# A change to a kernel

A Trainium2 kernel in raw Bass. Each change is traced through the code before it is run; then its result is given, and at the end why.

## The inputs

From the reference program:

~~~python
D_MODEL = 1024
BATCH = 1
SEQ = 256
DEPTH = 1
DEC_BATCH = 8
DEC_SEQ = 4
PAST_LEN = 256
PAGE_SIZE = 128
HEAD_DIM = 64
DSA_GROUPS = ((128, 1), (512, 4), (2048, 16))
DSA_HEADS = 4
DSA_BLOCK = 128
MOBA_HEADS = 4
MOBA_BLOCK = 256
MOBA_TOPK = 3
MOBA_Q_CHUNK = 64
ROT_DIM = HEAD_DIM // 4
ROPE_THETA = 500000.0
D_FF = -(-8 * D_MODEL // (3 * 256)) * 256
N_DSA_GROUPS = len(DSA_GROUPS)
DSA_WIDTH = N_DSA_GROUPS * DSA_HEADS * HEAD_DIM
DSA_OUT = DSA_HEADS * HEAD_DIM
MOBA_WIDTH = MOBA_HEADS * HEAD_DIM
W_IN_SPLITS = [DSA_WIDTH, 2 * DSA_WIDTH, 3 * DSA_WIDTH, 3 * DSA_WIDTH + MOBA_WIDTH,
               3 * DSA_WIDTH + 2 * MOBA_WIDTH, 3 * DSA_WIDTH + 3 * MOBA_WIDTH,
               3 * DSA_WIDTH + 3 * MOBA_WIDTH + D_MODEL]
W_IN_COLS = 3 * DSA_WIDTH + 3 * MOBA_WIDTH + 2 * D_MODEL
LN_EPS = 1e-5
ALPHA = (2 * DEPTH) ** 0.25
BETA = (8 * DEPTH) ** -0.25
kernel_name = "dilated_moba_gated_deepnorm_decoder_step"
_drawn_inputs = setup_inputs
def setup_inputs(seed: int = 0) -> dict:
    key = jax.random.key(seed)
    ks = jax.random.split(key, 24)
    f32 = jnp.float32
    nrm = lambda k, shape, s: jax.random.normal(k, shape, f32) * s
    n_pages = PAST_LEN // PAGE_SIZE
    n_used = DEC_BATCH * n_pages
    n_phys = n_used + max(1, n_used // 4)
    page_table = jax.random.permutation(ks[0], n_phys)[:n_used].reshape(DEC_BATCH, n_pages).astype(jnp.int32)
    lw = [min(w, PAST_LEN) for w, _ in DSA_GROUPS]
    return {
        'x_prompt': nrm(ks[1], (BATCH, SEQ, D_MODEL), 1.0),
        'x_sample': nrm(ks[2], (DEC_BATCH, DEC_SEQ, D_MODEL), 1.0),
        'cache_kv_a0': nrm(ks[3], (DEPTH, DEC_BATCH, lw[0], 2, DSA_HEADS, HEAD_DIM), 1.0),
        'cache_kv_a1': nrm(ks[4], (DEPTH, DEC_BATCH, lw[1], 2, DSA_HEADS, HEAD_DIM), 1.0),
        'cache_kv_a2': nrm(ks[5], (DEPTH, DEC_BATCH, lw[2], 2, DSA_HEADS, HEAD_DIM), 1.0),
        'cache_kv_b': nrm(ks[6], (DEPTH, n_phys, PAGE_SIZE, 2, MOBA_HEADS, HEAD_DIM), 1.0),
        'page_table': page_table,
        'c_prompt': nrm(ks[7], (BATCH, D_MODEL), 1.0),
        'c_sample': nrm(ks[8], (DEC_BATCH, D_MODEL), 1.0),
        'w_ada': nrm(ks[9], (DEPTH, D_MODEL, 6 * D_MODEL), 0.5 * D_MODEL ** -0.5),
        'b_ada': nrm(ks[10], (DEPTH, 6 * D_MODEL), 0.02),
        'w_in': nrm(ks[11], (DEPTH, D_MODEL, W_IN_COLS), D_MODEL ** -0.5),
        'w_pa': nrm(ks[12], (DEPTH, DSA_OUT, D_MODEL), DSA_OUT ** -0.5),
        'w_pb': nrm(ks[13], (DEPTH, MOBA_WIDTH, D_MODEL), MOBA_WIDTH ** -0.5),
        'w_o': nrm(ks[14], (DEPTH, D_MODEL, D_MODEL), BETA * D_MODEL ** -0.5),
        'ln1_g': 1.0 + nrm(ks[15], (DEPTH, D_MODEL), 0.02),
        'ln1_b': nrm(ks[16], (DEPTH, D_MODEL), 0.02),
        'w_up': nrm(ks[17], (DEPTH, D_MODEL, 2 * D_FF), D_MODEL ** -0.5),
        'w_down': nrm(ks[18], (DEPTH, D_FF, D_MODEL), BETA * D_FF ** -0.5),
        'ln2_g': 1.0 + nrm(ks[19], (DEPTH, D_MODEL), 0.02),
        'ln2_b': nrm(ks[20], (DEPTH, D_MODEL), 0.02),
    }
def setup_inputs(seed=0):
    import zlib
    import numpy as np
    out = dict(_drawn_inputs(seed))
    spreads = {}
    factors = {'cache_kv_b': 6.395, 'ln1_g': 7.707, 'ln1_b': 7.771, 'ln2_g': 8.014, 'ln2_b': 8.339}
    for name, (base, spread) in spreads.items():
        noise = np.random.default_rng([zlib.crc32(name.encode()), seed]).standard_normal(out[name].shape)
        drawn = base * np.exp(spread * noise) if base else spread * noise
        out[name] = __import__('jax').numpy.asarray(drawn.astype(out[name].dtype))
    for name, factor in factors.items():
        out[name] = (out[name] * factor).astype(out[name].dtype)
    return out
~~~

## The kernel

This version passes the check below. Parts that the changes do not touch are left out, as marked.

~~~python
import math
from contextlib import ExitStack
import concourse.bass as bass
from concourse import mybir
from concourse.alu_op_type import AluOpType as ALU
F32 = mybir.dt.float32
F32R = mybir.dt.float32r
ACT = mybir.ActivationFunctionType
D = 1024
KT = D // 128
PROMPT = 256
DEC_B, DEC_T = 8, 4
SAMPLE = DEC_B * DEC_T
# ... lines 14 to 17 left out
E = 64
ROT = E // 4
THETA = 500000.0
D_FF = -(-8 * D // (3 * 256)) * 256
FT = D_FF // 128
# ... lines 23 to 27 left out
SCALE = E ** -0.5
# ... lines 29 to 42 left out
def ropetables():
# ... lines 44 to 49 left out
    for base in (0, E):
# ... lines 51 to 55 left out
def prompt_mask(tile, group):
    import numpy as np
    q = tile * 128 + np.arange(128)[:, None]
    k = np.arange((tile + 1) * 128)[None, :]
    off = q - k
    ok = off >= 0
    if group < 3:
        ok = ok & (off <= WIN[group]) & (off % DIL[group] == 0)
    return np.where(ok, 0.0, NEG).astype(np.float32)
def row_of(r):
    return r // 32 + 4 * (r % 32 // 16), r % 16 // 4, r % 4
def sample_mask():
    import numpy as np
    b, _, t = row_of(np.arange(128))
    m = np.full((128, 832), NEG, np.float32)
    new_b, new_t = np.arange(SAMPLE) // DEC_T, np.arange(SAMPLE) % DEC_T
    def put(at, ok):
        m[:, at:at + ok.shape[1]] = np.where(ok, 0.0, NEG)
    put(0, np.arange(128)[None, :] >= t[:, None])
    put(160, np.arange(256)[None, :] % 4 == t[:, None])
    put(448, np.arange(64)[None, :] % 4 == t[:, None])
    put(544, np.ones((128, 256), bool))
    own = new_b[None, :] == b[:, None]
    put(128, own & (new_t[None, :] <= t[:, None]))
    put(416, own & (new_t[None, :] == t[:, None]))
    put(512, own & (new_t[None, :] == t[:, None]))
    put(800, own & (new_t[None, :] <= t[:, None]))
    return m
C_ID, C_ONE, C_ADA = 0, 128, 256
C_COS = C_ADA + 16
C_SIN = C_COS + TOK
C_MS = C_SIN + TOK
C_MA1 = C_MS + 832
C_MA0 = C_MA1 + 768
C_MB1 = C_MA0 + 384
C_MB0 = C_MB1 + 256
C_EPS = C_MB0 + 128
C_SELM = C_EPS + 1
C_SEL = C_SELM + 8
C_END = C_SEL + SAMPLE
def constants():
    import numpy as np
    c = np.zeros((128, C_END), np.float32)
    c[:, C_ID:C_ID + 128] = np.eye(128)
    c[:, C_ONE:C_ONE + 128] = 1.0 / D
    c[:, C_ADA:C_ADA + 9] = (np.arange(128) % 32)[:, None] == np.arange(9)[None, :]
    c[:, C_COS:C_COS + TOK], c[:, C_SIN:C_SIN + TOK] = ropetables()
    c[:, C_MS:C_MS + 832] = sample_mask()
    for g in range(3):
        c[:, C_MA1 + 256 * g:C_MA1 + 256 * (g + 1)] = prompt_mask(1, g)
        c[:, C_MA0 + 128 * g:C_MA0 + 128 * (g + 1)] = prompt_mask(0, g)
    c[:, C_MB1:C_MB1 + 256] = prompt_mask(1, 3)
    c[:, C_MB0:C_MB0 + 128] = prompt_mask(0, 3)
    c[:, C_EPS] = EPS
    b, h, t = row_of(np.arange(128))
    c[:, C_SELM:C_SELM + 8] = (b // 4 * 4 + h)[:, None] == np.arange(8)[None, :]
    c[:, C_SEL:C_SEL + SAMPLE] = (b * DEC_T + t)[:, None] == np.arange(SAMPLE)[None, :]
    return c
S_PIECES = [(0, 128), (160, 128), (288, 128), (448, 64), (544, 128), (672, 128), (128, 32), (416, 32), (512, 32), (800, 32)]
KEY_COLS = [(0, 128, 2, 0), (128, 256, 2, 160), (384, 64, 3, 0), (448, 256, 3, 96)]
NEW_AT = [(2, 128), (2, 416), (3, 64), (3, 352)]
V_PLACE = [(0, 2), (1, 2), (4, 0), (5, 0), (6, 0), (0, 3), (1, 3), (4, 1)]
SWAP = [(i + ROT // 2) % ROT if i < ROT else i for i in range(32)]
KV_LOADS = 3 + N_PAGES
KV_PLACES = 7
N_POOL_STORES = 8
def block_at(t, blk):
    if isinstance(blk, int):
        return t[:, blk, :]
    return t[:, bass.ds(blk, 1), :].rearrange("p a t -> p (a t)")
ADA_FIRST = (0, 4, 1, 5, 2, 6, 3, 7)
def ada_chunk(n):
    if n < MIX0:
        return ADA_FIRST[n]
    if n < GATE0:
        return N_ADA0 + (n - MIX0) // 2 if (n - MIX0) % 2 else None
    if ADA1 <= n < WO0:
        return 20 + n - ADA1
    if ADA2 <= n < ADA2 + 2:
        return 22 + n - ADA2
# ... lines 136 to 141 left out
N_ADA_BEFORE = [sum(ada_chunk(m) is not None for m in range(n)) for n in range(DOWN0 + 13)]
H_MIX, H_GATE, H_PAB, H_WO, H_UP, H_DOWN, H_END = (FIRST_HALF[n] for n in (MIX0, GATE0, PAB0, WO0, UP_FIRST, DOWN0, DOWN0 + 12))
MIX_N = 12
ROPED = (0, 1, 2, 3, 4, 5, 9, 10)
class Count:
    def __init__(self, sem):
        self.sem, self.n = sem, 0
    def up(self, ins):
        ins.then_inc(self.sem, 1)
        self.n = self.n + 1
def q_blk(g, hp):
    return 2 * g + hp if g < 3 else 18 + hp
def k_blk(g, hp):
    return 6 + 2 * g + hp if g < 3 else 20 + hp
def v_blk(g, hp):
    return 12 + 2 * g + hp if g < 3 else 22 + hp
def gate_slot(g):
    return 24 + g if g < 8 else ([12, 13, 14, 15, 16, 17, 22, 23])[g - 8]
UNITS = [(0, t, (h,)) for t in (1, 0) for h in range(4)] + [(1, t, (h, h + 1)) for t in (1, 0) for h in (0, 2)]
N_UNITS = len(UNITS)
def rows_before(u):
    return sum(len(heads) for _, _, heads in UNITS[:u])
def keys_of(u):
    br, t, _ = UNITS[u]
# ... lines 166 to 171 stand in the diff
    ctx = ExitStack()
    base = nc.sbuf_base if isinstance(nc.sbuf_base, int) else 0
    at = [(base + 63) // 64 * 64]
    def sb(name, shape, dt=F32, offset=None):
        size = 4
        for n in shape[1:]:
            size *= n
        if offset is None:
            offset = at[0]
            at[0] += (size + 31) // 32 * 32
        return nc.alloc_sbuf_tensor_at(name, list(shape), dt, offset=offset), offset
    xT, _ = sb("xT", [128, KT, TOK])
    act_hi, _ = sb("act_hi", [128, KT, TOK], F32R)
    act_lo, _ = sb("act_lo", [128, KT, TOK], F32R)
    raw, _ = sb("raw", [128, RAW, 2048])
    w_hi, _ = sb("w_hi", [128, SPLIT, 1024], F32R)
    w_lo, _ = sb("w_lo", [128, SPLIT, 1024], F32R)
    cst, _ = sb("cst", [128, C_END])
    qkvg, o_qkvg = sb("qkvg", [128, 32, TOK])
    kvin, _ = sb("kvin", [128, 2, 6, 256])
    kT, o_kT = sb("kT", [128, 1664])
    qz, o_qz = sb("qz", [128, 4, 2, 4, 48])
    tok, o_tok = sb("tok", [128, 3, 2, 1024])
    tmp, o_tmp = sb("tmp", [128, 3840])
    o_tokens, o_otok = sb("o_tokens", [128, 2, 2, 256])
    q_rows, _ = sb("q_rows", [128, 4, 2, 128], F32, o_otok)
    mod, _ = sb("mod", [128, 48, 9])
    rowbuf, _ = sb("rowbuf", [128, 3, 256])
    mod_t, _ = sb("mod_t", [128, 8, 9])
    c_z, _ = sb("c_z", [128, KT, 32])
    small, _ = sb("small", [128, 128])
    rows, _ = sb("rows", [64, 128])
    pages, _ = sb("pages", [1, DEC_B * N_PAGES], mybir.dt.int32)
    x_tok, _ = sb("x_tok", [128, 3, D], F32, o_tok)
    s_msk, _ = sb("s_msk", [128, 832], F32, o_tmp)
    s_prb, _ = sb("s_prb", [128, 832], F32, o_tmp + 832 * 4)
    s_prbT, _ = sb("s_prbT", [128, 10, 128], F32, o_qz)
    kc_a, _ = sb("kc_a", [128, 2, 704], F32, o_kT)
    kc_b, _ = sb("kc_b", [128, 2, 704], F32, o_tmp)
    newk, _ = sb("newk", [128, 2, 4, SAMPLE], F32, o_kT + 2 * 704 * 4)
    assert 2 * 704 + 2 * 4 * SAMPLE <= 1664
    msk, _ = sb("msk", [128, 768], F32, o_tmp)
    prb, _ = sb("prb", [128, 2, 768], F32, o_tmp + 768 * 4)
    prbT, _ = sb("prbT", [128, 2, 768], F32, o_tmp + 3 * 768 * 4)
    oT_hi, _ = sb("oT_hi", [128, 4, TOK], F32R, o_kT)
    oT_lo, _ = sb("oT_lo", [128, 4, TOK], F32R, o_qz)
    assert 4 * TOK <= 2 * 832 and 4 * TOK <= 4 * 2 * 4 * 48
    f_hi, _ = sb("f_hi", [128, FT, TOK], F32R, o_qkvg)
    f_lo, _ = sb("f_lo", [128, FT, TOK], F32R, o_qkvg + FT * TOK * 4)
    assert o_qkvg + 2 * FT * TOK * 4 <= o_tok
    ln_rows, _ = sb("ln_rows", [128, 2, D], F32, o_tok)
    y_tok, _ = sb("y_tok", [128, 3, D], F32, o_tok + 2 * D * 4)
    silu_t, _ = sb("silu_t", [128, 2, TOK], F32, o_tmp)
    f_t, _ = sb("f_t", [128, 2, TOK], F32, o_tmp + 2 * TOK * 4)
    rstd, _ = sb("rstd", [128, TOK], F32, o_tmp + 4 * TOK * 4)
    h_t, _ = sb("h_t", [128, 2, TOK], F32, o_tmp + 5 * TOK * 4)
    k_early, _ = sb("k_early", [128, 6, 256], F32, o_qkvg + 24 * TOK * 4)
    k_late, _ = sb("k_late", [128, 6, 256], F32, o_tmp + 3 * 768 * 4)
    v_more, _ = sb("v_more", [128, 6, 256], F32, o_kT)
    o_masked, _ = sb("o_masked", [128, 2, 512], F32, o_qkvg + 8 * TOK * 4)
    gated, _ = sb("gated", [128, 4, TOK], F32, o_tmp)
    shift, _ = sb("shift", [128, TOK], F32, o_tmp)
    off_mean, _ = sb("off_mean", [128, TOK], F32, o_tmp + TOK * 4)
    off_sq, _ = sb("off_sq", [128, TOK], F32, o_tmp + 2 * TOK * 4)
    h2_t, _ = sb("h2_t", [128, KT, TOK], F32, o_qkvg + 16 * TOK * 4)
    rope_t, _ = sb("rope_t", [128, 2, TOK], F32, o_tmp)
    ctok, _ = sb("ctok", [9, D], F32, o_tmp)
    lnp, _ = sb("lnp", [128, 80])
    st6, _ = sb("st6", [128, 3, 4, 6])
# ... lines 241 to 243 left out
    psum = nc.alloc_psum_tensor("psum", [128, 8, 512], F32)
    def sem(name):
        return nc.alloc_semaphore(name)
# ... lines 247 to 256 left out
    x_ready_act, x_ready_dve = sem("x_ready_act"), sem("x_ready_dve")
    rows_ready = sem("rows_ready")
    ada_row, ada_turned, ada_mod = sem("ada_row"), sem("ada_turned"), sem("ada_mod")
    h_ready, h_hi, h_lo = sem("h_ready"), sem("h_hi"), sem("h_lo")
    evicted, sin_done, cos_done, roped = sem("evicted"), sem("sin_done"), sem("cos_done"), sem("roped")
    x_scaled = sem("x_scaled")
    qz_zero, qz_ready = sem("qz_zero"), sem("qz_ready")
    tok_turned, v_tok, k_tok = sem("tok_turned"), sem("v_tok"), sem("k_tok")
    kt_turned, kt_x, kt_y, scored_s = sem("kt_turned"), sem("kt_x"), sem("kt_y"), sem("scored_s")
    max_s, exp_s, prob_s = sem("max_s"), sem("exp_s"), sem("prob_s")
    probT_turned, probT_s, pv_s = sem("probT_turned"), sem("probT_s"), sem("pv_s")
    scored, maxed, exped, turned, prbT_a, prbT_b, pv_done, o_ready = (sem(n) for n in (
        "scored", "maxed", "exped", "turned", "prbT_a", "prbT_b", "pv_done", "o_ready"))
    oT_turned, oT_h, oT_l = sem("oT_turned"), sem("oT_h"), sem("oT_l")
    gate_ready = sem("gate_ready")
    pab_done, gated_ready, merged, merged_hi, merged_lo = (sem(n) for n in (
        "pab_done", "gated_ready", "merged", "merged_hi", "merged_lo"))
    z_ready, shift_done, shift_ready, shifted, squared = (sem(n) for n in (
        "z_ready", "shift_done", "shift_ready", "shifted", "squared"))
    sums_done, off_ready, var_ready, std_ready, rstd_ready = (sem(n) for n in (
        "sums_done", "off_ready", "var_ready", "std_ready", "rstd_ready"))
    centred = sem("centred")
    centred_s, h2s_ready, pool_step, x1_scaled = (sem(n) for n in ("centred_s", "h2s_ready", "pool_step", "x1_scaled"))
    x1_ready, h2_ready, h2_hi, h2_lo = (sem(n) for n in ("x1_ready", "h2_ready", "h2_hi", "h2_lo"))
    silu_ready, f_ready, f_hi_ready, f_lo_ready = sem("silu_ready"), sem("f_ready"), sem("f_hi_ready"), sem("f_lo_ready")
    down_done, z2_ready, z2_turned = sem("down_done"), sem("z2_ready"), sem("z2_turned")
    masks_in, new_keys = sem("masks_in"), sem("new_keys")
    z2_kept, y_scaled, y_gained, y_done_pool = sem("z2_kept"), sem("y_scaled"), sem("y_gained"), sem("y_done_pool")
    var2, std2, rs2, y_norm, y_done = sem("var2"), sem("std2"), sem("rs2"), sem("y_norm"), sem("y_done")
    dve_link = Count(sem("dve_link"))
    sp_past = sem("sp_past")
    def raw_need(n, slot):
        extra = sum(1 for m in (PAB0, PAB0 + 1) if m % RAW == slot and n >= m)
        return 16 * (n // RAW + 1 + extra)
    UP_PAIRS = 3
    UP_TRIPS = PAIRS // UP_PAIRS
    w_in_v = w_in.rearrange("(k p) n -> p k n", p=128)
    w_ada_v = w_ada.rearrange("(k p) n -> p k n", p=128)
    w_o_v = w_o.rearrange("(k p) n -> p k n", p=128)
    w_up_v = w_up.rearrange("(k p) n -> p k n", p=128)
    w_pa_v = w_pa.rearrange("(k p) n -> p k n", p=128)
    w_pb_v = w_pb.rearrange("(k p) n -> p k n", p=128)
    w_down_v = w_down.rearrange("(k p) n -> p k n", p=128)
    def raw8(slot):
        return raw[:, slot, :].rearrange("p (k n) -> p k n", k=8)
    def raw_half(n_static_slot, hh, by_rows):
        if by_rows:
            return raw[:, n_static_slot, 1024 * hh:1024 * hh + 1024]
        return raw8(n_static_slot)[:, :, 128 * hh:128 * hh + 128]
    def kv_place(b, kind):
        return (b % 4, b // 4) if kind == 0 else V_PLACE[b]
    def kv_tiles(b, kind, tile, n=1):
        place, _ = kv_place(b, kind)
        if place < 5:
# ... lines 311 to 323 left out
    def split_hi(act, nb, slot4, rslot, hh, need, by_rows=False):
# ... lines 325 to 330 left out
        nc.scalar.activation(part(w_hi, slot4, by_rows), raw_half(rslot, hh, by_rows), ACT.Copy).then_inc(hi_ready, 1)
# ... lines 332 to 364 left out
    def _(sp):
# ... lines 366 to 368 left out
        def free_slot(n):
# ... lines 370 to 372 left out
            elif m >= 0:
                sp.wait_ge(lo_ready, FIRST_HALF[m + 1])
        def load(n, slot, src, dst):
            free_slot(n)
            sp.dma_start(dst, src).then_inc(raw_in[slot], 16)
# ... lines 378 to 389 left out
        def load_kv(b, kind):
# ... lines 391 to 393 left out
            src = cache_a[2][b, :, kind, :].rearrange("(g r) c -> g r c", r=16)[:, 0:4, :]
            sp.dma_start(kv_tiles(b, kind, 5)[0:64, 0, :], src).then_inc(s, 16)
# ... lines 396 to 399 left out
        def load_static(n):
            if ada_chunk(n) is not None:
                load_ada(n)
            elif n < PAB0:
                col = 3072 + 256 * (n - GATE0)
                load(n, n % RAW, w_in_v[:, :, col:col + 256], raw8(n % RAW))
            elif n < WO0:
# ... lines 407 to 410 left out
            elif n < UP_FIRST:
# ... lines 412 to 417 left out
        for n in range(MIX0, GATE0):
# ... lines 419 to 425 left out
            elif ada_chunk(n) is None:
# ... lines 427 to 468 left out
        for n in range(DOWN0, DOWN0 + 12):
            c, hcol = (n - DOWN0) % 6, (n - DOWN0) // 6
            nk = min(4, FT - 4 * c)
            dst = raw[:, n % RAW, 0:512 * nk].rearrange("p (k n) -> p k n", k=nk)
            load(n, n % RAW, w_down_v[:, 4 * c:4 * c + nk, 512 * hcol:512 * hcol + 512], dst)
        def store_prompt(t, c0, done):
            sp.wait_ge(done, t + 1)
            sp.dma_start(y_prompt[0, 128 * t:128 * t + 128, c0:c0 + 512], y_tok[:, t, c0:c0 + 512]).then_inc(y_stored, 16)
# ... lines 477 to 486 left out
    def mm3(out, hi_l, lo_l, hi_r, lo_r, start, stop):
        nc.tensor.matmul(out, hi_l, hi_r, start=start, stop=False, skip_group_check=True)
        nc.tensor.matmul(out, hi_l, lo_r, start=False, stop=False, skip_group_check=True)
        return nc.tensor.matmul(out, lo_l, hi_r, start=False, stop=stop, skip_group_check=True)
    def unit_mm(pe, nb, slot, bank, rhs_ready=None, before=0):
# ... lines 492 to 500 left out
    def ada_mm(pe, n):
        i, slot, bank = N_ADA_BEFORE[n], n % RAW, ada_bank(N_ADA_BEFORE[n])
# ... lines 503 to 505 left out
        for k in range(KT):
            q = 32 * (k % 4)
            mm = nc.tensor.matmul(psum[q:q + 32, bank, 0:256], c_z[:, k, :], raw8(slot)[:, k, :], start=(k < 4), stop=(k >= 4),
                                  skip_group_check=True)
        mm.then_inc(ada_used, 1)
    def ada_turn(pe, i):
        pe.wait_ge(ada_row, i + 1)
        for hh in range(2):
            mm = nc.tensor.matmul(psum[:, ada_bank(i), 256 + 9 * hh:256 + 9 * hh + 9], rowbuf[:, i % 3, 128 * hh:128 * hh + 128],
                                  cst[:, C_ADA:C_ADA + 9], start=True, stop=True, skip_group_check=True)
# ... lines 516 to 519 left out
    def _(pe):
# ... lines 521 to 557 left out
        for j in range(8):
# ... lines 559 to 562 left out
            for kind in range(2):
# ... lines 564 to 568 left out
                else:
                    pe.wait_ge(roped, k_blk(g, hp) + 1 if g < 3 else 15 + hp)
                    if j >= 2:
                        pe.wait_ge(k_tok, j - 1)
                blk = (v_blk if kind == 0 else k_blk)(g, hp)
                for t in range(2):
                    nc.tensor.transpose(psum[:, bank, 128 * t:128 * t + 128], qkvg[:, blk, 128 * t:128 * t + 128], ident)
                nc.tensor.transpose(psum[0:SAMPLE, bank, 256:384], qkvg[:, blk, PROMPT:TOK], ident).then_inc(tok_turned, 1)
# ... lines 577 to 579 left out
        def keys_turn(i):
# ... lines 581 to 588 left out
            for n, (tile, nr, _) in enumerate(kv_pieces()):
# ... lines 590 to 594 left out
        def sample_scores(quad):
# ... lines 596 to 600 left out
            for g, (c0, n, bank, o0) in enumerate(KEY_COLS):
                for q in range(4):
                    mm = nc.tensor.matmul(psum[32 * q:32 * q + 32, bank, o0:o0 + n], qz[:, g, hp, q, 16 * half:16 * half + 32],
                                          keys_at(q)[:, c0:c0 + n], start=(quad == 0 and g in (0, 2)), stop=(quad == 3),
                                          skip_group_check=True)
            mm.then_inc(scored_s, 1)
        def new_scores():
            pe.wait_ge(new_keys, 24)
            for g, (bank, o0) in enumerate(NEW_AT):
                for hp in range(2):
                    nc.tensor.matmul(psum[:, bank, o0:o0 + SAMPLE], q_rows[:, g, hp, :], newk[:, hp, g, :], start=False, stop=(hp == 1),
                                     skip_group_check=True)
        for i in range(6):
            keys_turn(i)
        sample_scores(0)
        keys_turn(6)
        keys_turn(7)
        unit_mm(pe, H_GATE, 0, 0)
        sample_scores(1)
        for i in range(8, 14):
            keys_turn(i)
        sample_scores(2)
        keys_turn(14)
        keys_turn(15)
        new_scores()
        sample_scores(3)
# ... lines 627 to 633 stand in the diff
        def sample_values(half):
            if half == 1:
                pe.wait_ge(masked_s, 1)
            for g in range(4):
                nc.tensor.matmul(psum[:, 7, 256 * (g // 3):256 * (g // 3) + 256], s_prbT[0:SAMPLE, 6 + g, :],
                                 tok[0:SAMPLE, 2, 1, 256 * g:256 * g + 256], start=(g == 0), stop=False,
                                 skip_group_check=True)
            for q in range(4):
                place, before = kv_place(4 * half + q, 1)
                pe.wait_ge(kv_in[place], 16 * KV_LOADS * (before + 1))
            for n, (tile, nr, br) in enumerate(((0, 128, 0), (1, 128, 0), (2, 128, 0), (5, 64, 0), (3, 128, 1), (4, 128, 1))):
                for q in range(4):
                    mm = nc.tensor.matmul(psum[32 * q:32 * q + 32, 7, 256 * br:256 * br + 256],
# ... lines 647 to 665 stand in the diff
            if u == 0:
                pe.wait_ge(probT_s, 2)
            else:
# ... lines 669 to 675 stand in the diff
            br, t, heads = UNITS[u]
            pe.wait_ge(prbT_a, u + 1)
            pe.wait_ge(prbT_b, min(u + 1, 4))
            if u >= 1:
                pe.wait_ge(o_ready, u)
            groups, n = (0, 1, 2) if br == 0 else (3,), 0
            for i, h in enumerate(heads):
                for g in groups:
                    for kb in range(t + 1):
                        mm = nc.tensor.matmul(psum[:, 6, E * i:E * i + E], prbT[:, u % 2, 128 * n:128 * n + 128],
                                              tok[:, kb, 1, 256 * g + E * h:256 * g + E * h + E],
                                              start=(g == groups[0] and kb == 0), stop=(g == groups[-1] and kb == t),
                                              skip_group_check=True)
                        n += 1
            mm.then_inc(pv_done, 1)
        def outputs_turn(br):
            for f in range(2):
                for t in range(2):
                    mm = nc.tensor.transpose(psum[:, 3 - br, 256 * f + 128 * t:256 * f + 128 * t + 128],
                                             o_tokens[:, t, br, 128 * f:128 * f + 128], ident)
            mm.then_inc(oT_turned, 1)
        for s in range(16):
            u = 24 + s
            if s >= 1:
                pe.wait_ge(acc_free[s % 2], u // 2)
# ... lines 701 to 708 stand in the diff
                prompt_values(s - 4)
            if s in (8, 13):
                sample_values(s // 13)
            if s == 14:
                pe.wait_ge(o_ready, 8)
                pe.wait_ge(maxed, 16)
                outputs_turn(0)
        pe.wait_ge(masked_s, 2)
        for f in range(4):
            for half in range(2):
                mm = nc.tensor.matmul(psum[:, 7, SAMPLE * f:SAMPLE * f + SAMPLE], o_masked[:, half, 128 * f:128 * f + 128],
                                      cst[:, C_SEL:C_SEL + SAMPLE], start=(f == 0 and half == 0), stop=(half == 1),
                                      skip_group_check=True)
        mm.then_inc(sel_done, 1)
        ada_mm(pe, ADA1)
        pe.wait_ge(o_ready, N_UNITS)
        outputs_turn(1)
        ada_mm(pe, ADA1 + 1)
        ada_turn(pe, 20)
        for h in range(4):
            nb = H_PAB + h
            pe.wait_ge(lo_ready, nb + 1)
            if h == 0:
# ... lines 732 to 748 left out
        def ones_mm(bank, src, m, first, last):
            return nc.tensor.matmul(psum[:, bank, 0:TOK], ones, src[:, m, :], start=first, stop=last)
        def sums(n):
# ... lines 752 to 754 left out
            mm = ones_mm(6, qkvg[:, 8:16, :], m, n == 0, n == KT - 1)
# ... lines 756 to 796 left out
        def up_pair(j, second=False):
            for q in range(4):
# ... lines 799 to 801 left out
                elif q < 2:
# ... lines 803 to 823 left out
        def down_mm(hcol, kk, m):
# ... lines 825 to 832 left out
            elif kk == FT - 2:
# ... lines 834 to 856 left out
    def _(act):
# ... lines 858 to 860 left out
        def ada_rows(i):
            act.wait_ge(ada_used, i + 1)
            nc.scalar.activation(rowbuf[:, i % 3, :], psum[:, ada_bank(i), 0:256], ACT.Copy).then_inc(ada_row, 1)
        def h_leading(k):
            act.wait_ge(h_ready, k + 1)
            nc.scalar.activation(act_hi[:, k, :], qkvg[:, k, :], ACT.Copy).then_inc(h_hi, 1)
        for i in range(N_ADA0):
            ada_rows(i)
            if i == 4:
                for j in range(2):
                    act.wait_ge(turned_x, j + 1)
                    nc.scalar.activation(xT[:, 4 * j:4 * j + 4, 0:128], psum[:, 1 + j, :].rearrange("p (k c) -> p k c", c=128),
                                         ACT.Copy).then_inc(x_ready_act, 1)
# ... lines 874 to 881 left out
        for c in range(MIX_N):
            for hh in range(2):
# ... lines 884 to 886 left out
                if c in ROPED:
                    act.wait_ge(half_used, nb + 1)
                    nc.scalar.activation(qkvg[:, 2 * c + hh, :], psum[:, hh, 0:TOK], ACT.Copy).then_inc(evicted, 1)
# ... lines 890 to 893 left out
        for j in range(8):
            act.wait_ge(tok_turned, 2 * j + 1)
            bank = 2 * (1 - j % 2)
            nc.scalar.activation(tok[:, 0:2, 1, 128 * j:128 * j + 128],
                                 psum[:, bank, 0:256].rearrange("p (t c) -> p t c", t=2), ACT.Copy)
            nc.scalar.activation(tok[0:SAMPLE, 2, 1, 128 * j:128 * j + 128], psum[0:SAMPLE, bank, 256:384],
                                 ACT.Copy).then_inc(v_tok, 1)
        for i in range(16):
            act.wait_ge(kt_turned, i + 1)
            if i >= 4:
                act.wait_ge(scored_s, i // 4)
            nc.scalar.activation(keys_at(i % 4)[:, 0:384], psum[:, 4 + 2 * (i % 2), 0:384], ACT.Copy).then_inc(kt_x, 1)
            if i in (5, 7):
                hi_static(act, H_GATE + i // 2)
        for br, (c0, c1) in enumerate(((0, 544), (544, 832))):
            act.wait_ge(max_s, br + 1)
            nc.scalar.activation(s_prb[:, c0:c1], s_msk[:, c0:c1], ACT.Exp, bias=small[:, 4 + br:5 + br], scale=SCALE,
                                 accum_out=small[:, 6 + br:7 + br]).then_inc(exp_s, 1)
        def softmax_exp(u):
            if u >= 2:
                act.wait_ge(turned, u - 1)
            if u == 0:
                act.wait_ge(probT_turned, 3)
            for i in range(len(UNITS[u][2])):
                r, n = rows_before(u) + i, keys_of(u)
                act.wait_ge(maxed, r + 1)
                nc.scalar.activation(prb[:, u % 2, i * n:i * n + n], msk[:, i * n:i * n + n], ACT.Exp,
                                     bias=small[:, 16 + r:17 + r], scale=SCALE, accum_out=small[:, 32 + r:33 + r]).then_inc(exped, 1)
        def prbT_copy(u):
            act.wait_ge(turned, u + 1)
# ... lines 924 to 930 stand in the diff
            if s >= 14:
                act.wait_ge(acc_free[s % 2], (24 + s) // 2)
            act.wait_ge(half_used, H_GATE + s + 1)
            if s == 8:
                act.wait_ge(tok_turned, 16)
            nc.scalar.activation(qkvg[:, gate_slot(s), :], psum[:, s % 2, 0:TOK], ACT.Copy).then_inc(acc_free[s % 2], 1)
            hi_static(act, H_GATE + s + AHEAD)
            if s == 2:
# ... lines 939 to 945 stand in the diff
            if 2 <= s < N_UNITS + 2:
                softmax_exp(s - 2)
            if 3 <= s < N_UNITS + 3:
                prbT_copy(s - 3)
            if s == 14:
                sigmoids(24, 28)
            if s == 15:
                sigmoids(28, 32)
        def oT_leading(br):
            act.wait_ge(oT_turned, br + 1)
            nc.scalar.activation(oT_hi[:, 2 * br:2 * br + 2, 0:PROMPT], psum[:, 3 - br, :].rearrange("p (k c) -> p k c", c=PROMPT),
                                 ACT.Copy).then_inc(oT_h, 1)
        oT_leading(0)
        act.wait_ge(sel_done, 1)
        nc.scalar.activation(oT_hi[:, :, PROMPT:TOK], psum[:, 7, 0:4 * SAMPLE].rearrange("p (k c) -> p k c", c=SAMPLE),
                             ACT.Copy).then_inc(oT_h, 1)
        ada_rows(20)
        oT_leading(1)
        act.wait_ge(acc_free[0], 20)
        act.wait_ge(acc_free[1], 20)
        sigmoids(12, 16)
        sigmoids(16, 18)
        sigmoids(22, 24)
        ada_rows(21)
        for h in range(4):
            hi_static(act, H_PAB + h + AHEAD)
            if h % 2 == 1:
                for m in range(2 * h - 2, 2 * h + 2):
                    act.wait_ge(merged, m + 1)
                    nc.scalar.activation(act_hi[:, m, :], qkvg[:, m, :], ACT.Copy).then_inc(merged_hi, 1)
        def square(m, ready, value):
            act.wait_ge(ready, value)
            nc.scalar.activation(qkvg[:, 8 + m, :], xT[:, m, :], ACT.Square).then_inc(squared, 1)
        for m in range(KT):
            if m < AHEAD:
                hi_static(act, H_WO + m + AHEAD)
            if m == SHIFT_BLOCKS:
                act.wait_ge(shift_done, 1)
                nc.scalar.activation(shift[:], psum[:, 2, 0:TOK], ACT.Copy, scale=float(KT // SHIFT_BLOCKS)).then_inc(shift_ready, 1)
# ... lines 985 to 998 left out
        nc.scalar.activation(small[:, 70:71], cst[:, C_EPS:C_EPS + 1], ACT.Sqrt)
        act.wait_ge(sums_done, 1)
        nc.scalar.activation(off_sq[:], psum[:, 3, 0:TOK], ACT.Square).then_inc(off_ready, 1)
        nc.scalar.activation(off_mean[:], psum[:, 3, 0:TOK], ACT.Copy).then_inc(off_ready, 1)
        act.wait_ge(var_ready, 1)
        nc.scalar.activation(rstd[:], off_sq[:], ACT.Sqrt, bias=cst[:, C_EPS:C_EPS + 1]).then_inc(std_ready, 1)
# ... lines 1005 to 1010 left out
        def h2_sample_leading(part_n, k0, k1):
            act.wait_ge(h2s_ready, part_n)
            nc.scalar.activation(act_hi[:, k0:k1, PROMPT:TOK], h2_t[:, k0:k1, PROMPT:TOK], ACT.Copy).then_inc(h2_hi, 1)
# ... lines 1014 to 1020 left out
        def up_pair(j, k, i):
            for q in range(4):
# ... lines 1023 to 1033 left out
                if q >= 2:
                    fi = j * 2 + (q - 2)
                    act.wait_ge(f_ready, fi + 1)
                    nc.scalar.activation(block_at(f_hi, fi), f_t[:, q - 2, :], ACT.Copy).then_inc(f_hi_ready, 1)
# ... lines 1038 to 1052 left out
        for t in range(3):
            nt = 128 if t < 2 else SAMPLE
            act.wait_ge(z2_turned, 10 + t)
            nc.scalar.activation(y_tok[0:nt, t, 0:512], psum[0:nt, t, :], ACT.Copy).then_inc(z2_kept, 1)
        nc.scalar.activation(small[:, 70:71], cst[:, C_EPS:C_EPS + 1], ACT.Sqrt)
        for t in range(3):
            nt = 128 if t < 2 else SAMPLE
            act.wait_ge(var2, t + 1)
            nc.scalar.activation(small[0:nt, 60 + t:61 + t], small[0:nt, 51 + 2 * t:52 + 2 * t], ACT.Sqrt,
                                 bias=cst[0:nt, C_EPS:C_EPS + 1]).then_inc(std2, 1)
# ... lines 1063 to 1067 left out
    def _(dve):
        V = nc.vector
# ... lines 1070 to 1083 left out
        def modulate_samples(dst, src, k, sh, sc):
            by_b = lambda i: mod[:, 8 * i + k:8 * i + k + 2, 1:9].unsqueeze(3).broadcast_to([128, 2, DEC_B, DEC_T])
            d4 = dst[:, k:k + 2, PROMPT:TOK].rearrange("p k (b t) -> p k b t", t=DEC_T)
            s4 = src[:, k:k + 2, PROMPT:TOK].rearrange("p k (b t) -> p k b t", t=DEC_T)
            link(V.tensor_tensor(d4, s4, by_b(sc), ALU.mult))
            link(V.tensor_tensor(d4, d4, by_b(sh), ALU.add))
        def modulate_prompt(dst, src, m, sh, sc, done):
            V.tensor_scalar(dst[:, m, 0:PROMPT], src[:, m, 0:PROMPT], mod[:, 8 * sc + m, 0:1], mod[:, 8 * sh + m, 0:1],
                            ALU.mult, ALU.add).then_inc(done, 1)
        def rest_of(src, m, leading, done):
            dve.wait_ge(leading, m + 1)
            V.tensor_tensor(act_lo[:, m, :], src[:, m, :], act_hi[:, m, :].bitcast(F32), ALU.subtract).then_inc(done, 1)
        def modulate_pair(p):
            dve.wait_ge(ada_mod, 2 * p + 2)
            modulate_samples(qkvg, xT, 2 * p, 0, 1)
            modulate_prompt(qkvg, xT, 2 * p, 0, 1, h_ready)
            modulate_prompt(qkvg, xT, 2 * p + 1, 0, 1, h_ready)
        for i in range(N_ADA0):
# ... lines 1102 to 1115 left out
            if i == 6:
                for k in range(6):
                    rest_of(qkvg, k, h_hi, h_lo)
        modulate_pair(3)
        lo_static(dve, H_MIX)
        rest_of(qkvg, 6, h_hi, h_lo)
        rest_of(qkvg, 7, h_hi, h_lo)
# ... lines 1123 to 1129 left out
        def rope_last(blk, ru, hh):
            dve.wait_ge(sin_done, ru + 1)
            dve.wait_ge(cos_done, ru + 1)
            V.tensor_tensor(block_at(qkvg, blk), block_at(qkvg, blk), rope_t[:, hh, :], ALU.add).then_inc(roped, 1)
        dve.wait_ge(tables_in, 16)
        for c in range(MIX_N):
            ru = 2 * ROPED.index(c) if c in ROPED else None
            for hh in range(2):
# ... lines 1138 to 1140 left out
                else:
                    dve.wait_ge(half_used, nb + 1)
                    V.tensor_copy(qkvg[:, 2 * c + hh, :], psum[:, hh, 0:TOK]).then_inc(acc_free[hh], 1)
# ... lines 1144 to 1160 left out
        for g in range(4):
            for hp in range(2):
                for h2 in range(2):
                    dst = qz[E * h2:E * h2 + E, g, hp, :, :].rearrange("p q (s c) -> p q s c", c=16)
                    dst = dst[:, :, 0:3:2, 8 * hp + 4 * h2:8 * hp + 4 * h2 + 4]
                    src = qkvg[E * h2:E * h2 + E, q_blk(g, hp), PROMPT:TOK].rearrange("p (s q t) -> p q s t", s=2, t=4)
                    ins = V.tensor_copy(dst, src)
        ins.then_inc(qz_ready, 1)
        dve.wait_ge(masks_in, 16)
        for i in range(16):
            dve.wait_ge(kt_turned, i + 1)
            if i >= 4:
                dve.wait_ge(scored_s, i // 4)
            V.tensor_copy(keys_at(i % 4)[:, 384:704], psum[:, 5 + 2 * (i % 2), 0:320]).then_inc(kt_y, 1)
            if i in (5, 7):
                lo_static(dve, H_GATE + i // 2)
            if i == 9:
                dve.wait_ge(ada_mod, N_ADA0 + MIX_N)
                gain, bias = (lnp[:, c:c + 8].unsqueeze(2).broadcast_to([128, 8, 9]) for c in (48, 56))
                link(V.tensor_tensor(mod_t[:, :, :], mod[:, 32:40, :], bias, ALU.mult))
                link(V.tensor_tensor(mod[:, 24:32, :], mod[:, 24:32, :], mod_t[:, :, :], ALU.add))
                link(V.tensor_tensor(mod[:, 32:40, :], mod[:, 32:40, :], gain, ALU.mult))
        dve.wait_ge(scored_s, 4)
        for j, (c0, c1, bank, o0) in enumerate(((0, 448, 2, 0), (448, 544, 3, 0), (544, 832, 3, 96))):
            ins = V.tensor_tensor_reduce(s_msk[:, c0:c1], psum[:, bank, o0:o0 + c1 - c0], cst[:, C_MS + c0:C_MS + c1],
                                         1.0, -3.0e38, ALU.add, ALU.max, small[:, j:j + 1])
            link(ins)
        link(V.tensor_tensor(small[:, 1:2], small[:, 0:1], small[:, 1:2], ALU.max))
        V.tensor_scalar(small[:, 4:5], small[:, 1:2], -SCALE, None, ALU.mult).then_inc(max_s, 1)
# ... lines 1190 to 1196 stand in the diff
                dve.wait_ge(exped, rows_before(u))
# ... lines 1198 to 1204 stand in the diff
        def prbT_copy(u):
            n = cols_of(u)
            if n > 512:
# ... lines 1208 to 1214 stand in the diff
            dve.wait_ge(exped, r1)
            link(V.reciprocal(small[:, 96 + r0:96 + r1], small[:, 32 + r0:32 + r1]))
            dve.wait_ge(pv_done, u + 1)
            for i, h in enumerate(heads):
                ins = V.tensor_scalar(o_tokens[:, t, br, E * h:E * h + E], psum[:, 6, E * i:E * i + E],
                                      small[:, 96 + r0 + i:97 + r0 + i], None, ALU.mult)
            ins.then_inc(o_ready, 1)
# ... lines 1222 to 1228 stand in the diff
                                      psum[:, 7, 256 * br:256 * br + 256].rearrange("p (j e) -> p j e", e=E), pick, ALU.mult)
            ins.then_inc(masked_s, 1)
        def oT_rest(br):
            dve.wait_ge(oT_h, 1 if br == 0 else 3)
            V.tensor_tensor(oT_lo[:, 2 * br:2 * br + 2, 0:PROMPT], psum[:, 3 - br, :].rearrange("p (k c) -> p k c", c=PROMPT),
                            oT_hi[:, 2 * br:2 * br + 2, 0:PROMPT].bitcast(F32), ALU.subtract).then_inc(oT_l, 1)
        for s in range(16):
            lo_static(dve, H_GATE + s + AHEAD)
            if s == 1:
                dve.wait_ge(exp_s, 2)
                link(V.reciprocal(small[:, 10:12], small[:, 6:8]))
                for br, (c0, c1) in enumerate(((0, 544), (544, 832))):
                    V.tensor_scalar(s_prb[:, c0:c1], s_prb[:, c0:c1], small[:, 10 + br:11 + br], None, ALU.mult).then_inc(prob_s, 1)
            if 2 <= s < N_UNITS + 2:
                softmax_max(s - 2)
            if 3 <= s < N_UNITS + 3:
                prbT_copy(s - 3)
            if s >= 4:
                out_copy(s - 4)
            if s == 9:
                own_rows(0)
            if s == 14:
                own_rows(1)
# ... lines 1252 to 1257 left out
        def merged_rest(m):
            dve.wait_ge(merged_hi, m + 1)
            V.tensor_tensor(act_lo[:, m, :], qkvg[:, m, :], act_hi[:, m, :].bitcast(F32), ALU.subtract).then_inc(merged_lo, 1)
        for h in range(4):
            dve.wait_ge(gate_ready, (1, 3, 3, 5)[h])
            for m in range(4):
# ... lines 1264 to 1270 left out
                gate = qkvg[:, gate_slot(blk + 8 * (h % 2)), :]
                dst = gated[:, m, :] if h % 2 else qkvg[:, blk, :]
# ... lines 1273 to 1374 left out
        def piece(t, q):
            nt = 128 if t < 2 else SAMPLE
            src = y_tok[0:nt, t, 256 * q:256 * q + 256] if q < 2 else psum[0:nt, t + 3 * (q - 2), 0:256]
            dve_link.up(V.bn_stats(st6[0:nt, t, q, :], src))
# ... lines 1379 to 1413 left out
        def biased(t, c0, scaled):
            nt = 128 if t < 2 else SAMPLE
            dve.wait_ge(y_scaled, scaled)
            V.scalar_tensor_tensor(y_tok[0:nt, t, c0:D], y_tok[0:nt, t, c0:D], small[0:nt, 63 + t:64 + t],
                                   ln_rows[0:nt, 1, c0:D], ALU.mult, ALU.add).then_inc(y_done, 1)
# ... lines 1419 to 1426 left out
    def _(pool):
# ... lines 1428 to 1430 left out
        def cos_mult(blk, ru):
            pool.wait_ge(evicted, ru + 1)
            nc.gpsimd.tensor_tensor(block_at(qkvg, blk), block_at(qkvg, blk), cst[:, C_COS:C_COS + TOK], ALU.mult).then_inc(cos_done, 1)
# ... lines 1434 to 1440 left out
        for g in range(4):
            for hp in range(2):
                nc.gpsimd.tensor_copy(newk[:, hp, g, :], qkvg[:, k_blk(g, hp), PROMPT:TOK]).then_inc(new_keys, 1)
        for h2 in range(2):
            pool.wait_ge(new_keys, 8 * h2 + 8)
            for g in range(4):
                for hp in range(2):
                    dst = q_rows[E * h2:E * h2 + E, g, hp, :].rearrange("p (q s c) -> p q s c", s=2, c=16)
                    src = qkvg[E * h2:E * h2 + E, q_blk(g, hp), PROMPT:TOK].rearrange("p (s q t) -> p q s t", s=2, t=4)
                    nc.gpsimd.tensor_copy(dst[:, :, :, 8 * hp + 4 * h2:8 * hp + 4 * h2 + 4], src).then_inc(new_keys, 1)
        pool.wait_ge(new_keys, 24)
        nc.gpsimd.tensor_scalar(xT[:], xT[:], ALPHA, None, ALU.mult).then_inc(x_scaled, 1)
        for kind, turned_to, done in ((0, k_tok, stored_k), (1, v_tok, stored_v)):
            pool.wait_ge(turned_to, 8)
            for g in range(4):
# ... lines 1456 to 1460 left out
                src = tok[0:SAMPLE, 2, kind, 256 * g:256 * g + 256]
                pool.dma_start(dst, src).then_inc(done, 16)
        for m in range(KT):
            pool.wait_ge(gated_ready, 8 * (m // 4) + 4 + m % 4 + 1)
            nc.gpsimd.tensor_tensor(qkvg[:, m, :], qkvg[:, m, :], gated[:, m % 4, :], ALU.add).then_inc(merged, 1)
# ... lines 1466 to 1482 left out
        def h2_sample(k0, k1):
            nk = k1 - k0
            hs, by_token = h2_t[:, k0:k1, PROMPT:TOK], rstd[:, PROMPT:TOK].unsqueeze(1).broadcast_to([128, nk, SAMPLE])
            hs4 = hs.rearrange("p k (b t) -> p k b t", t=DEC_T)
            by_batch = lambda i: mod[:, 8 * i + k0:8 * i + k1, 1:9].unsqueeze(3).broadcast_to([128, nk, DEC_B, DEC_T])
# ... lines 1488 to 1520 left out
_OUTS = [(1, PROMPT, D), (DEC_B, DEC_T, D)] + \
        [(1, 1, min(w, PROMPT), 2, 4, E) for w in WIN] + [(1, 1, PROMPT, 2, 4, E)] + \
        [(1, DEC_B, b, 2, 4, E) for b in BUF] + [(1, DEC_B, DEC_T, 2, 4, E)]
def kernel(**inputs):
# ... lines 1525 to 1535 left out
    outs = [nc.dram_tensor(f"out_{i}", shape, F32, kind="ExternalOutput").ap() for i, shape in enumerate(_OUTS)]
# ... lines 1537 to 1548 left out
~~~

## The check

Each version is built for the chip and then run in the instruction-level simulator with its race detector on. The run must end, and the outputs must be finite and agree with the reference within bounds. A version can fail by a data race, a semaphore race, a deadlock, NaN or inf, wrong values, a read of memory that it has not written, or a refusal by the build. The simulator fills memory that was never written with NaN and refuses most reads of bytes that still belong to an earlier tile.

## Change 1, to the kernel above

~~~diff
--- before.py
+++ after.py
@@ -166,6 +166,17 @@
     return (3 if br == 0 else 1) * 128 * (t + 1)
 def cols_of(u):
     return keys_of(u) * len(UNITS[u][2])
+def scores_of(s):
+    if 2 <= s < 10:
+        return (s - 2, s - 1) if s % 2 == 0 else ()
+    return (s - 2,) if s < N_UNITS + 2 else ()
+def scored_by(u):
+    return u // 2 + 1 if u < 8 else u - 3
+def score_col(u, i):
+    br, t, _ = UNITS[u]
+    return (768 if t else 512) * (u % 2) if br == 0 else 512 * i
+def turn_banks(u):
+    return (5, 7) if u < 4 else (4, 5)
 def build(nc, x_prompt, x_sample, cache_a, cache_rows, cache_b, page_table, c_prompt, c_sample, w_ada, b_ada, w_in,
           w_pa, w_pb, w_o, ln1_g, ln1_b, w_up, w_down, ln2_g, ln2_b, const,
           y_prompt, y_sample, kv_prompt, kv_sample):
@@ -627,7 +638,7 @@
         def sample_probs_turn():
             pe.wait_ge(prob_s, 2)
             for n, (c0, nc_) in enumerate(S_PIECES):
-                mm = nc.tensor.transpose(psum[0:nc_, 4 + n // 4, 128 * (n % 4):128 * (n % 4) + 128],
+                mm = nc.tensor.transpose(psum[0:nc_, 5 + n // 4, 128 * (n % 4):128 * (n % 4) + 128],
                                          s_prb[:, c0:c0 + nc_], ident)
                 if n in (3, 7, 9):
                     mm.then_inc(probT_turned, 1)
@@ -647,19 +658,19 @@
                                           s_prbT[0:nr, n, 32 * q:32 * q + 32], kv_tiles(4 * half + q, 1, tile)[0:nr, 0, :],
                                           start=False, stop=(n == 5), skip_group_check=True)
             mm.then_inc(pv_s, 1)
-        def prompt_scores(u):
-            br, t, heads = UNITS[u]
-            if u >= 1:
-                pe.wait_ge(maxed, rows_before(u))
+        def prompt_scores(us):
+            if us[0] >= 1:
+                pe.wait_ge(maxed, rows_before(us[0]))
+            br, t, _ = UNITS[us[0]]
             nk = 128 * (t + 1)
-            for i, h in enumerate(heads):
-                p0, c0 = E * (h % 2), 512 * i
-                for g in ((0, 1, 2) if br == 0 else (3,)):
-                    mm = nc.tensor.matmul(psum[:, 2 + c0 // 512, c0 % 512:c0 % 512 + nk],
-                                          qkvg[p0:p0 + E, q_blk(g, h // 2), 128 * t:128 * t + 128],
-                                          qkvg[p0:p0 + E, k_blk(g, h // 2), 0:nk], start=True, stop=True,
-                                          skip_group_check=True)
-                    c0 += nk
+            for n, g in enumerate((0, 1, 2) if br == 0 else (3,)):
+                for u in us:
+                    for i, h in enumerate(UNITS[u][2]):
+                        p0, c0 = E * (h % 2), score_col(u, i) + nk * n
+                        mm = nc.tensor.matmul(psum[:, 2 + c0 // 512, c0 % 512:c0 % 512 + nk],
+                                              qkvg[p0:p0 + E, q_blk(g, h // 2), 128 * t:128 * t + 128],
+                                              qkvg[p0:p0 + E, k_blk(g, h // 2), 0:nk], start=True, stop=True,
+                                              skip_group_check=True)
             mm.then_inc(scored, 1)
         def prompt_turn(u):
             pe.wait_ge(exped, rows_before(u + 1))
@@ -669,7 +680,7 @@
                 pe.wait_ge(prbT_a, u)
                 pe.wait_ge(prbT_b, min(u, 4))
             for n in range(cols_of(u) // 128):
-                mm = nc.tensor.transpose(psum[:, 4 + n // 4, 128 * (n % 4):128 * (n % 4) + 128],
+                mm = nc.tensor.transpose(psum[:, turn_banks(u)[n // 4], 128 * (n % 4):128 * (n % 4) + 128],
                                          prb[:, u % 2, 128 * n:128 * n + 128], ident)
             mm.then_inc(turned, 1)
         def prompt_values(u):
@@ -701,8 +712,8 @@
                 unit_mm(pe, H_GATE + s, s % SPLIT, s % 2)
             if s == 2:
                 sample_probs_turn()
-            if 2 <= s < N_UNITS + 2:
-                prompt_scores(s - 2)
+            if scores_of(s):
+                prompt_scores(scores_of(s))
             if 3 <= s < N_UNITS + 3:
                 prompt_turn(s - 3)
             if 4 <= s < N_UNITS + 4:
@@ -924,7 +935,7 @@
             if u >= 2:
                 act.wait_ge(pv_done, u - 1)
             n = min(512, cols_of(u))
-            nc.scalar.activation(prbT[:, u % 2, 0:n], psum[:, 4, 0:n], ACT.Copy).then_inc(prbT_a, 1)
+            nc.scalar.activation(prbT[:, u % 2, 0:n], psum[:, turn_banks(u)[0], 0:n], ACT.Copy).then_inc(prbT_a, 1)
         def sigmoids(c0, c1):
             nc.scalar.activation(qkvg[:, c0:c1, :], qkvg[:, c0:c1, :], ACT.Sigmoid).then_inc(gate_ready, 1)
         for s in range(16):
@@ -939,7 +950,7 @@
                 for n0, n1, rows_n, turned_n in ((0, 3, 128, 1), (3, 4, 64, 1), (4, 6, 128, 2), (6, 8, SAMPLE, 2), (8, 10, SAMPLE, 3)):
                     act.wait_ge(probT_turned, turned_n)
                     c0 = 128 * (n0 % 4)
-                    src = psum[0:rows_n, 4 + n0 // 4, c0:c0 + 128 * (n1 - n0)].rearrange("p (k c) -> p k c", c=128)
+                    src = psum[0:rows_n, 5 + n0 // 4, c0:c0 + 128 * (n1 - n0)].rearrange("p (k c) -> p k c", c=128)
                     ins = nc.scalar.activation(s_prbT[0:rows_n, n0:n1, :], src, ACT.Copy)
                     if n1 in (8, 10):
                         ins.then_inc(probT_s, 1)
@@ -1190,7 +1201,7 @@
         V.tensor_scalar(small[:, 5:6], small[:, 2:3], -SCALE, None, ALU.mult).then_inc(max_s, 1)
         def softmax_max(u):
             br, t, heads = UNITS[u]
-            dve.wait_ge(scored, u + 1)
+            dve.wait_ge(scored, scored_by(u))
             if u == 0:
                 dve.wait_ge(probT_turned, 3)
             else:
@@ -1198,7 +1209,7 @@
             n, m0 = keys_of(u), ((C_MA0, C_MA1), (C_MB0, C_MB1))[br][t]
             for i in range(len(heads)):
                 r = rows_before(u) + i
-                src = psum[:, 2:4, :].rearrange("p b c -> p (b c)")[:, 512 * i:512 * i + n]
+                src = psum[:, 2:5, :].rearrange("p b c -> p (b c)")[:, score_col(u, i):score_col(u, i) + n]
                 link(V.tensor_tensor_reduce(msk[:, i * n:i * n + n], src, cst[:, m0:m0 + n], 1.0, -3.0e38, ALU.add, ALU.max,
                                             small[:, 112 + r:113 + r]))
                 V.tensor_scalar(small[:, 16 + r:17 + r], small[:, 112 + r:113 + r], -SCALE, None, ALU.mult).then_inc(maxed, 1)
@@ -1208,7 +1219,7 @@
                 dve.wait_ge(turned, u + 1)
                 if u >= 2:
                     dve.wait_ge(pv_done, u - 1)
-                V.tensor_copy(prbT[:, u % 2, 512:n], psum[:, 5, 0:n - 512]).then_inc(prbT_b, 1)
+                V.tensor_copy(prbT[:, u % 2, 512:n], psum[:, turn_banks(u)[1], 0:n - 512]).then_inc(prbT_b, 1)
         def out_copy(u):
             br, t, heads = UNITS[u]
             r0, r1 = rows_before(u), rows_before(u + 1)
@@ -1222,7 +1233,7 @@
         def own_rows(half):
             dve.wait_ge(pv_s, half + 1)
             if half == 0:
-                dve.wait_ge(scored, 8)
+                dve.wait_ge(scored, scored_by(7))
             pick = cst[:, C_SELM + 4 * half:C_SELM + 4 * half + 4].unsqueeze(2).broadcast_to([128, 4, E])
             for br in range(2):
                 ins = V.tensor_tensor(o_masked[:, half, 256 * br:256 * br + 256].rearrange("p (j e) -> p j e", e=E),
~~~

### Trace

1. Hunks in order.
 - New helpers `scores_of`, `scored_by`, `score_col` and `turn_banks` give step pairs, semaphore targets, score columns and transpose banks.
 - `sample_probs_turn`: PSUM banks 4,5,6 become 5,6,7.
 - `prompt_scores(us)`: one or two units per call, group loop outside, one `scored` increment per call, banks 2 to 4.
 - `prompt_turn`: banks (5,7) for u<4, else (4,5).
 - The s loop calls `prompt_scores(scores_of(s))`.
 - ACT `prbT_copy` and the s_prbT copies read the new banks.
 - DVE `softmax_max`: waits `scored_by(u)` and reads view `2:5` at `score_col`.
 - DVE `prbT_copy` reads `turn_banks(u)[1]`.
 - `own_rows` waits `scored_by(7)`.

2. Schedule. UNITS: u0-3 are (0,1,h), u4-7 are (0,0,h), u8,9 are (1,1,pair), u10,11 are (1,0,pair). `scores_of` gives s=2:(0,1), 4:(2,3), 6:(4,5), 8:(6,7), nothing at 3,5,7,9, then 10:(8), 11:(9), 12:(10), 13:(11). From s=14 the condition `s < N_UNITS + 2` fails. Each unit is scored once.

3. Does `scored_by` match? After s=2,4,6,8,10,11,12,13 `scored` is 1 to 8. `scored_by` gives u0,1:1; u2,3:2; u4,5:3; u6,7:4; u8:5; u9:6; u10:7; u11:8. All agree. Any wait on `scored` in the omitted SP or Pool lines cannot be checked from the print; the diff changes the two printed waits.

4. Columns. With t=1, nk=256: the even unit takes 0,256,512 and the odd unit 768,1024,1280. Each 256-wide piece stays within one 512-column bank: even in banks 2,2,3; odd in 3 (offset 256),4,4. With t=0, nk=128: 0,128,256 in bank 2 and 512,640,768 in bank 3. For br=1, `512 * i` is as before. The reader slice `[768:1536]` lies in the 1536-column view of three banks, and 768 is its width, so it matches `keys_of`. Unit 3 reads the same columns as unit 1, unit 2 the same as unit 0.

5. Flags. Each score matmul has `start=True, stop=True` and a single contribution. Unit 0's piece 512 clears written-bits in bank 3 after unit 1's piece 768 is written. Does that lose data? The Trainium skill's PSUM page says only bits are cleared, not data, and nothing accumulates afterwards in those columns. No loss.

6. Row tiles. Heads 0 and 1 read partitions 0-63 and 64-127, so a pair interleaves two row tiles without a wait. The tensor engine page allows such matmuls to overlap, and the PSUM page warns that different row tiles may not access one bank at once. The t=1 order is:
 - 0: (bank 2, rows 0)
 - 1: (bank 3, rows 64)
 - 2: (bank 2, rows 0)
 - 3: (bank 4, rows 64)
 - 4: (bank 3, rows 0)
 - 5: (bank 4, rows 64)
 Neighbours always hit different banks. Bank 3 is shared by matmuls 1 and 4. Matmul 3 uses the same array rows as 1, so it streams after 1; matmuls start in program order, so 4 starts no earlier than 3. Thus 1 has streamed its columns before 4 begins. The bytes are disjoint (offsets 256-511 against 0-255). Whether the simulator demands a semaphore here is not printed. For t=0, bank 2 belongs to one row tile and bank 3 to the other. This remains a small risk, not a found collision.

7. Is bank 4 free at s=2? Its earlier reader is ACT's key copy, `4 + 2 * (i % 2)`, last at i=14. `prob_s` 2 needs `exp_s` 2, incremented by ACT after all sixteen copies in its FIFO. `sample_probs_turn` waits `prob_s` 2 just before the scores. The same wait follows DVE's three reads of banks 2 and 3 into s_msk, and DVE's `kt_y` copies from banks 5 and 7. Banks 2 to 7 are closed.

8. Sample probabilities. Pieces 0-3 are in bank 5, 4-7 in 6, 8-9 in 7. ACT's source `5 + n0 // 4` matches: (0,3),(3,4) bank 5, (4,6),(6,8) bank 6, (8,10) bank 7. While ACT reads them PE writes scores in 2,3,4, so there is no bank in common. `prompt_turn(0)` overwrites 5 and 7 only after `pe.wait_ge(probT_s, 2)`, reached by the last copy from bank 7.

9. First transposes. Unit 0 has 768 columns: blocks 0-3 in bank 5, 4-5 in bank 7. ACT copies 512 from 5, DVE 256 from 7. At the same time DVE may read unit 1's scores in 3 and 4. Distinct. Unit 1's transposes wait `prbT_a` 1 and `prbT_b` 1. Old bank 4 would now clash with unit 1's scores; the move prevents it.

10. Score reuse. At s=4 PE waits `maxed >= rows_before(2)` = 2, met only after DVE finishes units 0 and 1 (the reduce is linked before the scalar op). At s=6 it waits 4, at s=8 6, at s=10 8, then 10, 12 and 14. Bank 4's last score reader is unit 3; the s=6 wait of `maxed` 4 covers it, and `prompt_turn(4)` first writes bank 4 at s=7. Later scores use only banks 2 and 3.

11. Bank 7 against `sample_values(0)` at s=8. DVE's last copy from bank 7 is unit 3, `prbT_b` 4. `prompt_turn(4)` at s=7 waits `prbT_b, min(4, 4)`, so it is complete first. Units 4-7 have 384 columns, 8-9 have 512, 10-11 have 256: none exceeds 512, so the second bank is not used again and `prbT_b` stops at 4 as waited. Bank 7's accumulation between s=8 and s=13 is undisturbed.

12. Deadlock. PE at s=4 needs DVE's `softmax_max(1)` at DVE s=3, which comes before `prbT_copy(0)`. It needs `scored` 1 and `exped` 1; ACT's `softmax_exp(0)` needs `maxed` 1 and `probT_turned` 3. None needs a later PE step. For s=6, unit 3 needs `scored` 2 from s=4 and `exped` 3, which may need `turned` 1 from PE s=3. For s=10, unit 7 needs `scored` 4 from s=8 and `exped` 7, with `turned` 5 from s=8. All come earlier in PE order.

13. `o_masked` starts at block 8 and spans 1024 floats, blocks 8-11: the keys of groups 1 and 2. `own_rows(0)` waits `scored` 4, the end of pair (6,7), so every group 0-2 score is done. Remaining scores use blocks 18-21. Gate evictions go to 24-31, 12-17, 22, 23, never a score operand. `outputs_turn(0)` in bank 3 still waits `maxed` 16, all rows.

14. Weighing. Counts, banks and columns agree on every engine. The riskiest access is bank 3 shared by two row tiles within a t=1 pair; the loop order, with matmul 3 between on the same rows as matmul 1, separates them. The riskiest new bank, 4, is closed by `pe.wait_ge(maxed, rows_before(us[0]))` and `prob_s`. A pass is forecast, with residual doubt on the row-tile rule and unseen waits on `scored`.

Verdict before the run: it passes the check (chance of passing: 82 in 100).

### Result

The version failed with a data race.

~~~text
PsumBankConflict: PSUM bank conflict (core 0): DVE READ(psum) and the earlier PE WRITE(psum) both use PSUM bank 2, partitions 0-31, and nothing orders them: the earlier instruction is PE instruction #1050 and engine DVE is only synchronized with PE instructions through #1049.
Prior Instruction I-2131 :  PE Matmult out=[dt.float32@psum_set+1024:[[4096, 128], [1, 128]]] in=[dt.float32@qkvg_56_set+5760:[[9216, 64], [1, 128]], dt.float32@qkvg_56_set+5184:[[9216, 64], [1, 128]]] start_tensor_calc=True stop_tensor_calc=True tile_size=(64, 128) tile_position=(0, 0) 
Current Instruction I-6044 : DVE TENSOR_TENSOR_REDUCE_ADD_MAX wait:S[scored_s]>=4 out=[dt.float32@s_msk_72_set:[[832, 128], [1, 448]], dt.float32@small_68_set:[[128, 128], [1, 1]]] in=[dt.float32@psum_set+1024:[[4096, 128], [1, 448]], dt.float32@cst_55_set+848:[[3257, 128], [1, 448]], -300000000000000000000000000000000000000, 1] isa_opcode=174 verify=True op_name=TENSOR_TENSOR_REDUCE_ADD_MAX rd1_en=True subdim=0 shape=CustomDveShape.TTSS imm2=0.0 row=1 perf_max=0 stateful=False 
~~~

## Trying a fix

The message sets DVE instruction I-6044, the sample softmax reading bank 2 columns 0-447 into `s_msk`, against PE matmul I-2131, #1050, writing bank 2. Its inputs start at 5760 = 20 * 288 and 5184 = 18 * 288: `k_blk(3, 0)` and `q_blk(3, 0)` at t=0, which is unit 10. `scores_of(0)` misses `2 <= s < 10`, and `return (s - 2,) if s < N_UNITS + 2 else ()` gives `(-2,)`; `scores_of(1)` gives `(-1,)`. `UNITS[-2]` is unit 10. `us[0] >= 1` is false, so no `maxed` wait applies. The write follows `sample_scores(3)`, beyond the count in `scored_s` 4. Both calls also increment `scored` early. The change dropped the lower bound of the old `if 2 <= s < N_UNITS + 2:`. The repair belongs in the helper: empty tuples at steps 0 and 1.

~~~diff
--- before.py
+++ after.py
@@ -170,5 +170,5 @@
     if 2 <= s < 10:
         return (s - 2, s - 1) if s % 2 == 0 else ()
-    return (s - 2,) if s < N_UNITS + 2 else ()
+    return (s - 2,) if 10 <= s < N_UNITS + 2 else ()
 def scored_by(u):
     return u // 2 + 1 if u < 8 else u - 3
~~~

Steps 0 and 1 now score nothing, so bank 2 is first rewritten at s=2, behind `prob_s` 2 and thus behind all three DVE reads. `scored` then gains exactly eight increments, at s=2, 4, 6, 8, 10, 11, 12 and 13, as `scored_by` expects. No space or count is added. The first fault may have hidden one in bank 3, shared by two row tiles, or a left-out wait on `scored`; neither looks likely. Chance of passing: 85 in 100.

The patched version failed with a data race.

~~~text
PsumBankConflict: PSUM bank conflict (core 0): PE WRITE(psum) and the earlier PE WRITE(psum) both use PSUM bank 3, partitions 0-31, and nothing orders them: the earlier instruction is PE instruction #1109 and engine PE is only synchronized with PE instructions through #1073. PSUM collision: two Tensor Engine matmuls from different row tiles (stationary operands at SBUF partitions 64 and 0, tiling mode 64x128) write the same PSUM bank quadrant (partitions 0-127 and 0-127) without ordering. The PE array runs different row tiles of one tiling mode concurrently; on trn2 this is NRT error 1004 (PSUM_COLLISION) at 4 or more fp32 columns per matmul and silently wrong sums at 1-2 columns. Order the two with a semaphore wait, or put them on different banks. (neuron-cc's scheduler fences such pairs, in a pass concourse does not run; Tile serializes the accesses to each PSUM bank.)
[cut]
~~~

### A second try, on top of the first

The bank 2 fault is gone; its cause was right, and the run now shows a fault that it hid. The message names two PE writes in bank 3, operands at partitions 64 and 0; it is cut before the instructions. They fit the t=1 pair at s=2: unit 1 starts at column 768, bank 3, with `p0` = 64; unit 0's third group starts at 512, also bank 3, with `p0` = 0. Scoring both units in one call leaves no wait between the two. Program order and matmul 3 do not order them, contrary to step 6. Units 2 and 3 do the same. The repair needs a semaphore raised by the first and awaited before the second. Separate banks would need four for scores, while 5 and 7 hold transposes.

~~~diff
--- before.py
+++ after.py
@@ -281,4 +281,5 @@
     oT_turned, oT_h, oT_l = sem("oT_turned"), sem("oT_h"), sem("oT_l")
     gate_ready = sem("gate_ready")
+    row_step = sem("row_step")
     pab_done, gated_ready, merged, merged_hi, merged_lo = (sem(n) for n in (
         "pab_done", "gated_ready", "merged", "merged_hi", "merged_lo"))
@@ -668,8 +669,12 @@
                     for i, h in enumerate(UNITS[u][2]):
                         p0, c0 = E * (h % 2), score_col(u, i) + nk * n
+                        if t == 1 and len(us) == 2 and n == 2 and u == us[0]:
+                            pe.wait_ge(row_step, u // 2 + 1)
                         mm = nc.tensor.matmul(psum[:, 2 + c0 // 512, c0 % 512:c0 % 512 + nk],
                                               qkvg[p0:p0 + E, q_blk(g, h // 2), 128 * t:128 * t + 128],
                                               qkvg[p0:p0 + E, k_blk(g, h // 2), 0:nk], start=True, stop=True,
                                               skip_group_check=True)
+                        if t == 1 and len(us) == 2 and n == 0 and u == us[1]:
+                            mm.then_inc(row_step, 1)
             mm.then_inc(scored, 1)
         def prompt_turn(u):
~~~

The odd unit's first matmul raises `row_step` to 1 at s=2 and 2 at s=4; the even unit's third waits for that value, so both bank 3 pairs are ordered and no wait precedes its increment. For t=0, banks 2 and 3 each keep one row tile, and between calls the `maxed` waits order the reuse. One more semaphore is used. Left-out waits on `scored` remain the main doubt. Chance of passing: 87 in 100.

The patched version passed the check.

The passing run confirms that both races are gone under the checker; the patched version was not run on a chip. It cures the second fault. It gives up the overlap of each t=1 pair's third even-unit matmul with the odd unit's first, and the PE instructions behind the wait are held with that matmul. "The repair needs a semaphore" is too strong: the tool's message allows different banks too. The first try's "neither looks likely" was wrong about the row tiles.

## Why change 1 failed

Two engines that touch one PSUM bank and quadrant need ordering, by the Trainium skill's PSUM page; the old guard `if 2 <= s < N_UNITS + 2:` kept every score behind `prob_s`. The same page leaves two row tiles writing one bank to software. Before the change each unit of the first eight kept one row tile, and each unit after unit 0 waited for `maxed`. A chip can meet either collision, and can lose sample scores to the early write.

The trace in hindsight. Step 2 is where it went wrong. It ran `scores_of` from s=2 upward and said "Each unit is scored once." The loop is `for s in range(16)`, and the removed guard also excluded s=0 and s=1.

Step 3 inherits the error. The two stray calls leave `scored` at 2 before s=2, and it ends at 10, not 8. The `scored_by` waits are therefore met too early: unit 0's wait for 1 holds before its scores exist, and `own_rows(0)`'s wait for 4 is met at s=4. Step 13's reason is false too: `scored` 4 is not the end of pair (6,7). Its conclusion about the group 0-2 scores still holds, because `own_rows(0)` also waits for `pv_s` 1, and PE issues `sample_values(0)` after that pair at s=8. Step 12 ties `scored` 2 to s=4 and `scored` 4 to s=8, but they are reached at s=1 and s=4. It also puts `turned` 5 at s=8, but `prompt_turn(4)` raises it at s=7; the order still holds. Step 14's "Counts, banks and columns agree on every engine" fails on the counts, and its claim that the loop order separates the two row tiles repeats the error of step 6.

Step 7 covers only scores issued after `pe.wait_ge(prob_s, 2)`, which is first reached at s=2.

Step 6 listed the right matmuls and banks but argued from streaming order, and so called the pair "a small risk, not a found collision." The run after the first try stopped there. The patched version adds the `row_step` wait between matmuls 1 and 4 and passes.

To carry over. When a loop guard with a lower bound is replaced by a helper's truthiness, evaluate the helper at every loop index, the ones below the old bound first. Negative Python indices pick real units silently and add semaphore increments. When units on different row tiles are merged into one call, look for a shared PSUM bank and quadrant. Where they are of one tiling mode, order the writes there with a wait or an explicit drain, or give the row tiles different banks; issue order alone is not enough.
